# A change to a kernel

A Trainium2 kernel in Tile. Each change is traced through the code before it is run; then its result is given, and at the end why.

## The inputs

From the reference program:

~~~python
D_MODEL = 1024
BATCH = 1
SEQ = 1024
DEPTH = 1
MEM_LEN = 256
N_MIXERS = 4
GROUP_WIDTH = D_MODEL // N_MIXERS
N_HEADS = 4
HEAD_DIM = GROUP_WIDTH // N_HEADS
GLA_KEY_DIM = HEAD_DIM // 2
GLA_LOWRANK = 16
GLA_GATE_NORM = 16.0
GDN_CONV = 4
CHUNK = 64
ROPE_BASE = 10000.0
XATTN_HEADS = 4
XATTN_HEAD_DIM = D_MODEL // XATTN_HEADS
D_FF = 2816
FFN_CONV = 3
EPS = 1e-6
IN_SPLITS = (
    GROUP_WIDTH, GROUP_WIDTH, GROUP_WIDTH, GROUP_WIDTH,
    GROUP_WIDTH, GROUP_WIDTH, GROUP_WIDTH, N_HEADS, N_HEADS, GROUP_WIDTH,
    N_HEADS * GLA_KEY_DIM, N_HEADS * GLA_KEY_DIM, GROUP_WIDTH, GLA_LOWRANK, GROUP_WIDTH,
    GROUP_WIDTH, GROUP_WIDTH, GROUP_WIDTH, GROUP_WIDTH,
)
IN_WIDTH = sum(IN_SPLITS)
kernel_name = 'hybrid_parallel_heads_decoder'
~~~

The reference program's inputs, by name, type and shape:

~~~text
x: float32 [1, 1024, 1024]
mem: float32 [1, 256, 1024]
positions: int32 [1, 1024]
mix_norm_w: float32 [1, 1024]
w_in: float32 [1, 1024, 3864]
gdn_conv_w: float32 [1, 4, 768]
gdn_a_log: float32 [1, 4]
gdn_dt_bias: float32 [1, 4]
gdn_norm_w: float32 [1, 64]
gla_gk_up: float32 [1, 16, 128]
gla_gk_bias: float32 [1, 128]
gla_norm_w: float32 [1, 64]
hgrn_lb_logits: float32 [1, 256]
hgrn_norm_w: float32 [1, 64]
w_out: float32 [1, 1024, 1024]
xattn_norm_w: float32 [1, 1024]
mem_norm_w: float32 [1024]
xattn_wq: float32 [1, 1024, 1024]
xattn_wk: float32 [1, 1024, 1024]
xattn_wv: float32 [1, 1024, 1024]
xattn_wo: float32 [1, 1024, 1024]
ffn_norm_w: float32 [1, 1024]
ffn_up: float32 [1, 1024, 5632]
ffn_conv_w: float32 [1, 3, 5632]
ffn_down: float32 [1, 2816, 1024]
final_norm_w: float32 [1024]
~~~

## The kernel

This version passes the check below. Parts that the changes do not touch are left out, as marked.

~~~python
import math
from contextlib import ExitStack
import numpy as np
import concourse.bass as bass
import concourse.tile as tile
from concourse import bass_utils, mybir
F32 = mybir.dt.float32
F32R = mybir.dt.float32r
I32 = mybir.dt.int32
AF = mybir.ActivationFunctionType
ALU = mybir.AluOpType
AX = mybir.AxisListType
PSUM = bass.MemoryType.PSUM
DRAM = bass.MemoryType.DRAM
P = 128
T = 1024
D = 1024
NK = 8
# ... lines 19 to 21 left out
HD = 64
EPS = 1e-6
# ... lines 24 to 26 left out
def _consts():
    parts = []
    at = 0
    def add(name, a):
        nonlocal at
        a = np.asarray(a, np.float32).reshape(P, -1)
        _COLS[name] = (at, at + a.shape[1])
        at += a.shape[1]
        parts.append(a)
# ... lines 36 to 78 left out
def tt(e, out, a, b, op):
    e.tensor_tensor(out=out, in0=a, in1=b, op=op)
def setup(K, tc, ctx, consts):
    nc = K.nc = tc.nc
    K.tc = tc
    K.cp = ctx.enter_context(tc.tile_pool(name="cpool", bufs=1, reuse_waits="tile"))
    K.dp = ctx.enter_context(tc.tile_pool(name="dpool", bufs=1, space=DRAM))
    ci = K.cp.tile([P, P], F32, name="id")
    nc.sync.dma_start(out=ci, in_=consts[:, 0:P])
    ones = K.cp.tile([P, P], F32, name="ones")
    nc.gpsimd.memset(ones, 1.0)
    K.eps = K.cp.tile([P, 1], F32, name="eps")
    nc.gpsimd.memset(K.eps, EPS)
    K.mixers = ExitStack()
    K.mc = K.mixers.enter_context(tc.tile_pool(name="mc", bufs=1, side="right", reuse_waits="tile"))
    ct = K.mc.tile([P, NCONST - P], F32, name="consts")
    own = {"id": ci, "ones": ones}
    K.c = lambda n: own[n] if n in own else ct[:, _COLS[n][0] - P:_COLS[n][1] - P]
    K.load_consts = lambda: nc.sync.dma_start(out=ct, in_=consts[:, P:])
def mx(K, name):
    return K.px.tile([P, 512], F32, tag="mx", name=name)
def mm(K, out, l, r, start=True, stop=True, **kw):
    K.nc.tensor.matmul(out, lhsT=l, rhs=r, start=start, stop=stop, **kw)
def rsqrt(K, out, x, scale):
    K.nc.scalar.activation(out, x, AF.Ln, bias=K.eps, scale=scale)
    K.nc.scalar.activation(out, out, AF.Exp, scale=-0.5)
def rsqrt_few(K, y, t, x, scale):
    V = K.nc.vector
    V.tensor_scalar(x, x, scale, EPS, op0=ALU.mult, op1=ALU.add)
    V.tensor_scalar(y.bitcast(I32), x.bitcast(I32), 1, None, op0=ALU.logical_shift_right)
    V.tensor_scalar(y.bitcast(I32), y.bitcast(I32), -1, 0x5F3759DF, op0=ALU.mult, op1=ALU.add)
    for _ in range(3):
        tt(V, t, y, y, ALU.mult)
        V.scalar_tensor_tensor(t, t, -0.5, x, op0=ALU.mult, op1=ALU.mult)
        V.scalar_tensor_tensor(y, t, 1.5, y, op0=ALU.add, op1=ALU.mult)
HT = [slice(0, 64), slice(64, 128)]
HN = [slice(64, 128), slice(0, 64)]
class Thread:
    def __init__(self, K, name, psum, pool, bufs):
        self.K, self.name, self.psum, self.pool, self.bufs = K, name, psum, pool, bufs
    def mx(self, name):
        return self.psum.tile([P, 512], F32, tag="mx", name=name)
    def tile(self, shape, tag, name=None, dt=F32):
        return self.pool.tile(shape, dt, tag=self.name + tag, name=name or tag, bufs=self.bufs.get(tag, 1))
# ... lines 123 to 133 left out
    ps = th.mx(name)
# ... lines 135 to 140 left out
    th.K.nc.sync.dma_start(out=t, in_=src.rearrange("a p t -> p a t")[:, :, g * GT:(g + 1) * GT])
# ... lines 142 to 145 left out
        th.K.nc.sync.dma_start(out=t[b * 32:b * 32 + 32],
                               in_=src[:, (b ^ 1) * 32:(b ^ 1) * 32 + 32, g * GT:(g + 1) * GT].rearrange("a p t -> p a t"))
# ... lines 148 to 153 left out
def output(th, ops, o, g, sums, gate=None):
    K = th.K
# ... lines 156 to 163 left out
        K.nc.sync.dma_start(out=t, in_=gate[g * GT:(g + 1) * GT, :].rearrange("(i t) c -> t i c", t=P))
        tt(K.nc.vector, y, ops, flat(t), ALU.mult)
    K.nc.sync.dma_start(out=o[g * GT:(g + 1) * GT, :].rearrange("(i t) c -> t i c", t=P),
                        in_=y.rearrange("p (i c) -> p i c", i=2))
# ... lines 168 to 171 left out
def out_product(th, st, mv, o, g, sums, order=range(8), gate=None):
    ops = th.mx("ops")
# ... lines 174 to 182 left out
    V, S_ = nc.vector, nc.scalar
# ... lines 184 to 191 left out
    for i, src in enumerate((alog, dtb)):
# ... lines 193 to 201 left out
    S_.activation(e, e, AF.Exp, scale=-1.0)
    V.tensor_scalar(d, e, 2.0, None, op0=ALU.add)
# ... lines 204 to 211 left out
    V.scalar_tensor_tensor(s, x, 0.0, s, op0=ALU.max, op1=ALU.add)
    V.tensor_scalar(s, s, al[:, 0:1], -1.0, op0=ALU.mult, op1=ALU.mult)
    for j in range(2):
        V.tensor_tensor_scan(gc[:, j, :], K.c("ones")[0:32, 0:C], s[:, j, :], 0.0, op0=ALU.mult, op1=ALU.add)
# ... lines 216 to 220 left out
    for c0, src, rows in ((0, gc, slice(0, 32)), (32, bb, slice(32, 64))):
# ... lines 222 to 243 left out
    G = K.nc.gpsimd
# ... lines 245 to 248 left out
def gdn_conv(K, G_, th, n, p, convw, done):
    nc = K.nc
    V, S_, G = nc.vector, nc.scalar, nc.gpsimd
# ... lines 252 to 257 left out
        ps = th.mx("nat")
# ... lines 259 to 284 left out
    def evac(hf, acc):
# ... lines 286 to 294 left out
        if n != "v":
            sq = th.tile([P, T], "sq")
            S_.square(sq, c_)
            sums = [th.mx("ss") for _ in range(2)]
# ... lines 299 to 311 left out
def gdn_solve(K, G_, th):
    nc = K.nc
    V, G = nc.vector, nc.gpsimd
# ... lines 315 to 332 left out
    for t, name in ((Tn, "dn"), (TT, "dt")):
        dd = K.dp.tile([2, 2, 32, 32, 32], F32, name=name)
# ... lines 335 to 341 left out
    for e in range(4):
# ... lines 343 to 345 left out
        for h in range(2):
            lo, hi = slice(h * 64, h * 64 + 32), slice(h * 64 + 32, h * 64 + 64)
# ... lines 348 to 357 left out
def gdn_scan(K, G_, th, done, o, sums, gate):
    nc = K.nc
    V, S_, G = nc.vector, nc.scalar, nc.gpsimd
    us = lambda t, g: t.rearrange("p (a n) -> p a n", a=2)[:, :, g * 4:g * 4 + 4]
    us4 = lambda t, g: bc(us(t, g), 3, C)
    def spread(g, at):
        t = th.tile([P, 2, 4, C], "gsp")
        for h in range(2):
            row = G_.dgc[h:h + 1].rearrange("o (a n) c -> o a n c", a=2)[:, :, g * 4:g * 4 + 4, :]
# ... lines 367 to 430 left out
        out_product(th, st, mv, o, g, sums, order=(7, 3, 6, 2, 5, 1, 4, 0), gate=gate)
        yield
def state_and_output(th, g, kn, F, carry, st, mv, o, sums, hist):
    K = th.K
# ... lines 435 to 455 left out
    V, S_ = nc.vector, nc.scalar
# ... lines 457 to 467 left out
    for i, (turn, add) in enumerate(((0.25, math.pi / 2), (0.0, 0.0))):
# ... lines 469 to 471 left out
        V.tensor_scalar(n, n, magic, magic, op0=ALU.add, op1=ALU.subtract)
# ... lines 473 to 486 left out
    V, S_, G = nc.vector, nc.scalar, nc.gpsimd
# ... lines 488 to 548 left out
def gated(K, ths, nh, load_q, load_k, load_f, zv, o, sums):
    nc = K.nc
    V, S_, G = nc.vector, nc.scalar, nc.gpsimd
# ... lines 552 to 556 left out
    block = [(a * 2 + n // 2) * nh for a, n in where]
# ... lines 558 to 567 left out
    def group(th, Qd, g):
# ... lines 569 to 605 left out
        for u, (a, n) in enumerate(where):
            for h in range(nh):
                x0 = (a * nh + h) * HD
# ... lines 609 to 624 left out
        ops = th.mx("ops")
        cells = [(u, a, n, h) for u, (a, n) in enumerate(where) for h in range(nh)]
        begun = set()
        for own in (True, False):
            for u, a, n, h in cells:
                x0 = (a * nh + h) * HD
                r = ops[half[u], n // 2 * 256 + x0:n // 2 * 256 + x0 + HD]
                if own:
                    mm(K, r, ST[half[u], block[u] + h, :], v[half[u], n // 2, x0:x0 + HD], half[u].start not in begun,
                       False, skip_group_check=True)
# ... lines 635 to 642 left out
        K.nc.sync.dma_start(out=dst.rearrange("p (a n) c -> p a (n c)", a=2),
                            in_=zq.rearrange("a p t -> p a t")[HT[h], :, g * GT:(g + 1) * GT])
# ... lines 645 to 648 left out
    V, S_ = nc.vector, nc.scalar
    for hf in range(2):
        sl = slice(hf * 512, hf * 512 + 512)
        ps = th.mx("lrp")
# ... lines 653 to 661 left out
        V.tensor_scalar(e, ny, 40.0, None, op0=ALU.min)
        S_.activation(e, e, AF.Exp)
        S_.activation(e, e, AF.Ln, bias=1.0)
        tt(V, e, e, ny, ALU.max)
        S_.activation(ny, e, AF.Exp, scale=-1.0 / 16)
# ... lines 667 to 669 left out
        K.nc.sync.dma_start(out=dst.rearrange("p n c -> p (n c)"), in_=zqk[0, h * 32:h * 32 + 32, g * GT:(g + 1) * GT])
    def load_k(th, g):
        t = th.tile([P, 4, C], "l1")
        K.nc.sync.dma_start(out=t.rearrange("p n c -> p (n c)"), in_=zqk[1, :, g * GT:(g + 1) * GT])
# ... lines 674 to 676 left out
    at, left = 0, list(enumerate(chains))
# ... lines 678 to 694 left out
class Pool:
    def __init__(self, pool, bufs):
        self.pool, self.bufs = pool, bufs
    def tile(self, shape, dt, tag, name):
        return self.pool.tile(shape, dt, tag=tag, name=name, bufs=self.bufs.get(tag, 1))
def split(K, src, hi, lo, g=None, eng=None):
    nc = K.nc
    if g is None:
        nc.scalar.copy(hi, src)
        tt(nc.vector, lo, src, hi.bitcast(F32), ALU.subtract)
    else:
        nc.scalar.mul(hi, src, g)
        nc.vector.scalar_tensor_tensor(lo, src, g, hi.bitcast(F32), op0=ALU.mult, op1=ALU.subtract)
class Split:
    def __init__(self, hi, lo):
        self.hi, self.lo = hi, lo
    def __getitem__(self, k):
        return Split(self.hi[k], self.lo[k])
def weights(K, shape, loads):
    raw = K.wp.tile([P] + shape, F32, tag="raw", bufs=2, name="raw")
    loads(raw)
    s = Split(*(K.wp.tile([P] + shape, F32R, tag=n, bufs=K.wbufs, name=n) for n in ("whi", "wlo")))
    split(K, raw, s.hi, s.lo)
    return s
def wcols(K, w, c0):
    def loads(raw):
        K.nc.sync.dma_start(out=raw, in_=w[:, c0:c0 + P].rearrange("(k p) n -> p k n", p=P))
    return weights(K, [NK, P], loads)
def mm3(K, outs, w, xs, first, last):
    nc = K.nc
    for o, x in zip(outs, xs):
        nc.tensor.matmul(o, lhsT=w.hi, rhs=x.hi, start=first, stop=False)
        nc.tensor.matmul(o, lhsT=w.hi, rhs=x.lo, start=False, stop=False)
    for o, x in zip(outs, xs):
        nc.tensor.matmul(o, lhsT=w.lo, rhs=x.hi, start=False, stop=last)
def project(K, w, xs, evac, name):
    for hf in range(len(xs[0])):
        acc = K.pm.tile([P, 512], F32, tag="mm", name=name)
# ... lines 733 to 735 left out
def wrows(K, w, c0, n=256):
    parts = []
    for kh in range(2):
        def loads(raw):
            K.nc.sync.dma_start(out=raw, in_=w[kh * 512:kh * 512 + 512, c0:c0 + n].rearrange("(k p) n -> p k n", p=P))
        parts.append(weights(K, [4, n], loads))
    return parts
def project_nat(K, ws, xs, evac, name, each=2):
    n = ws[0].hi.shape[2]
    for j in range(len(xs) // each):
        acc = K.pm.tile([P, 512], F32, tag="mm", name=name)[:, 0:each * n].rearrange("p (t n) -> p t n", n=n)
        for t in range(each):
            for k in range(NK):
                mm3(K, [acc[:, t, :]], xs[each * j + t][k], [ws[k // 4][:, k % 4, :]], k == 0, k == NK - 1)
# ... lines 750 to 759 left out
               pool.tile([P, NK, 512], F32R, tag="h", name=f"hl{hf}")) for hf in range(2)]
    return [[t[hf][:, k, :] for hf in range(2)] for k in range(NK)]
def gained(K, t, ps, g, hi, lo):
    t = t[:, 0:g.shape[1] * ps.shape[2]].rearrange("p (n m) -> p n m", n=g.shape[1])
    tt(K.nc.vector, t, ps, bc(g, 2, ps.shape[2]), ALU.mult)
    K.nc.scalar.copy(hi, t)
    tt(K.nc.gpsimd, lo, t, hi.bitcast(F32), ALU.subtract)
# ... lines 767 to 773 stand in the diff
def start(K, sp, x, xT, h, gain, r8, rbc, banks):
    nc = K.nc
    s = sp.tile([P, 2, 8], F32, name="ssx")
    xs = []
    for i in range(8):
        t = sp.tile([P, D], F32, tag="x", bufs=4, name="x")
        nc.sync.dma_start(out=t, in_=x[i * P:(i + 1) * P, :])
        xs.append(t)
    for i in range(8):
        st = sp.tile([P, NK, P], F32, tag="st", bufs=2, name="st")
        for kh in range(2):
            ks = slice(kh * 4, kh * 4 + 4)
# ... lines 786 to 790 left out
            gained(K, sp.tile([P, 512], F32, tag="gd", bufs=2, name="gd"), ps, gain[:, ks], d.hi, d.lo)
            nc.scalar.copy(st[:, ks], ps)
        nc.sync.dma_start(out=xT[i // 4][:, i % 4], in_=st)
        sq = sp.tile([P, D], F32, tag="sqn", name="sqn")
        nc.scalar.activation(sq, xs[i], AF.Square, accum_out=s[:, 0, i:i + 1])
        if i % 4 == 3:
            hf = i // 4
            e = slice(hf * 4, hf * 4 + 4)
            rsqrt_few(K, r8[:, e], s[:, 1, e], s[:, 0, e], 1.0 / D)
            spread_rows(K, sp, r8[:, e], 4, banks[0], rbc[hf])
def memory(K, sp, mem, wk, wv, gm, banks):
# ... lines 802 to 804 left out
    ms = [sp.tile([P, D], F32, name=f"m{i}") for i in range(2)]
    for i, m in enumerate(ms):
        nc.sync.dma_start(out=m, in_=mem[i * P:(i + 1) * P, :])
    first = wcols(K, wk, 0)
    K.load_consts()
    for i, m in enumerate(ms):
        for j in range(2):
# ... lines 812 to 815 left out
            gained(K, sp.tile([P, 512], F32, tag="gd", bufs=2, name="gd"), ps.rearrange("p (k t) -> p k t", t=P), gm[:, 4 * j:4 * j + 4], d.hi, d.lo)
        sq = sp.tile([P, D], F32, tag="sqn", name="sqn")
        nc.scalar.activation(sq, m, AF.Square, accum_out=s[:, 0, i:i + 1])
    r = s[:, 1]
    rsqrt_few(K, r, s[:, 2], s[:, 0], 1.0 / D)
    rb = sp.tile([P, 256], F32, name="rbm")
    spread_rows(K, sp, r, 2, banks[0], rb)
    res = []
    for w_, name in ((wk, "kd"), (wv, "vd")):
        dst = K.dp.tile([4, P, 512], F32, name=name)
        for j in range(4):
            ps = K.pm.tile([P, 512], F32, tag="mm", name="kps")
            for n in range(2):
                w = first if name == "kd" and j == n == 0 else wcols(K, w_, (2 * j + n) * P)
                for k in range(NK):
                    mm3(K, [ps[:, n * 256:n * 256 + 256]], w[:, k, :], [mT[:, k, :]], k == 0, k == NK - 1)
            t = sp.tile([P, 512], F32, tag="kv", bufs=3, name="kv")
            tt(nc.vector, pairs(t), pairs(ps), bc(rb, 1, 2), ALU.mult)
            nc.sync.dma_start(out=dst[j], in_=t)
        res.append(dst)
    return res
def two_heads(K, d, e):
    return weights(K, [4, 256], lambda raw: K.nc.sync.dma_start(
        out=raw, in_=d[2 * e:2 * e + 2].rearrange("h p (n m) -> p h n m", n=2)))
def values_out(K, pool, vd, wo, out):
    nc = K.nc
    for hd in range(4):
        if hd % 2 == 0:
            vs = two_heads(K, vd, hd // 2)
        for c in range(2):
            cs = slice(c * 512, (c + 1) * 512)
            w = weights(K, [2, 512], lambda raw: nc.sync.dma_start(
                out=raw, in_=wo[hd * 256:(hd + 1) * 256, cs].rearrange("(n p) c -> p n c", p=P)))
            for m in range(2):
                acc = K.pm.tile([P, 512], F32, tag="mm", name="vwo")
                for n in range(2):
                    mm3(K, [acc], vs[:, hd % 2 * 2 + n, m * P:(m + 1) * P], [w[:, n, :]], n == 0, n == 1)
                t = pool.tile([P, 2, 256], F32, tag="zev", bufs=3, name="zev")
                nc.scalar.copy(flat(t), acc)
                nc.sync.dma_start(out=out[(2 * hd + m) * P:(2 * hd + m + 1) * P, cs], in_=flat(t))
class Sums:
    def __init__(self, K, pool):
        self.K, self.pool = K, pool
        self.acc = [None, None]
    def add(self, hf, t):
        nc = self.K.nc
        sq = wide(self.pool, "sq")
        nc.scalar.square(sq, t)
        if self.acc[hf] is None:
            self.acc[hf] = wide(self.pool, f"acc{hf}")
# ... lines 866 to 890 stand in the diff
           gla_gk_up, gla_gk_bias, gla_norm_w, hgrn_lb_logits, hgrn_norm_w, w_out, xattn_norm_w, mem_norm_w,
           xattn_wq, xattn_wk, xattn_wv, xattn_wo, ffn_norm_w, ffn_up_w, ffn_conv_w, ffn_down, final_norm_w, out):
    ctx = ExitStack()
    K = Kern()
    with ctx:
        setup(K, tc, ctx, consts)
        nc = tc.nc
        V, S_, G = nc.vector, nc.scalar, nc.gpsimd
        x, mem, out = x[0], mem[0], out[0]
        ident = K.c("id")
        rbc = K.rbc = [K.mc.tile([P, 512], F32, name=f"rbc{hf}") for hf in range(2)]
        r8 = K.cp.tile([P, 8], F32, name="r8")
        psums = ExitStack()
        K.pm = psums.enter_context(tc.tile_pool(name="pm", bufs=2, space=PSUM, reuse_waits="tile"))
        pa, pb, pc = (psums.enter_context(tc.tile_pool(name="p" + n, bufs=2, space=PSUM, reuse_waits="tile")) for n in "abc")
        hps = ExitStack()
        h1p = hps.enter_context(tc.tile_pool(name="h1p", bufs=4, reuse_waits="tile"))
        wts = ExitStack()
        K.wp = wts.enter_context(tc.tile_pool(name="wp", bufs=1, reuse_waits="tile"))
        K.wbufs = 3
        xT = K.dp.tile([2, P, 4, NK, P], F32, name="xT")
        xp = new_x(h1p)
        with tc.tile_pool(name="sp", bufs=1, side="right", reuse_waits="tile") as sp:
            bank = lambda pool: (lambda name: pool.tile([P, 512], F32, tag="mx", name=name))
            cols = K.cp.tile([P, 80], F32, name="cols")
            at = {}
            def columns(c0, vectors):
                rows = sp.tile([64, P], F32, tag=f"rows{c0}", name="rows")
                n = 0
                for name, ap in vectors:
                    k = max(math.prod(ap.shape) // P, 1)
                    at[name] = (c0 + n, c0 + n + k)
                    dst = rows[n:n + k, :]
                    if math.prod(ap.shape) < P:
                        for j in range(2):
                            nc.sync.dma_start(out=dst[:, j * HD:(j + 1) * HD], in_=ap)
                    else:
                        flat_ap = ap if len(ap.shape) == 1 else ap.rearrange(
                            "a b -> (a b)" if len(ap.shape) == 2 else "a b c -> (a b c)")
                        nc.sync.dma_start(out=dst, in_=flat_ap.rearrange("(r c) -> r c", c=P))
                    n += k
                ps = bank(pc)("cols")
                nc.tensor.transpose(ps[:, 0:n], rows[0:n], ident[0:n, 0:n])
                V.tensor_copy(cols[:, c0:c0 + n], ps[:, 0:n])
            columns(0, [("mem", mem_norm_w), ("mix", mix_norm_w)])
            col = lambda name: cols[:, at[name][0]:at[name][1]]
            kd, vd = memory(K, sp, mem, xattn_wk[0], xattn_wv[0], col("mem"), [bank(pa), bank(pb)])
            start(K, sp, x, xT, xp, col("mix"), r8, rbc, [bank(pc), bank(pb)])
            columns(16, [("xattn", xattn_norm_w), ("ffn", ffn_norm_w), ("conv", gdn_conv_w), ("gkb", gla_gk_bias),
# ... lines 940 to 945 left out
        vod = K.dp.tile([D, D], F32, name="vod")
# ... lines 947 to 958 left out
        mp = phase.enter_context(tc.tile_pool(name="mp", bufs=1, side="right", reuse_waits="tile"))
        tB = Thread(K, "b", pb, mp, {"hist": 2})
        G_ = Kern()
        G_.tb = mp.tile([P, 32, C], F32, name="tb")
        G_.gb = mp.tile([P, 128], F32, name="gb")
        sums = mp.tile([P, 4, 8, 4], F32, name="sums")
# ... lines 965 to 1006 left out
        with tc.tile_pool(name="gp", bufs=1, side="right", reuse_waits="tile") as gp:
# ... lines 1008 to 1039 left out
        with tc.tile_pool(name="gq", bufs=1, side="right", reuse_waits="tile") as gq:
# ... lines 1041 to 1053 left out
            for m, name in enumerate(("gdn_n", "gla_n", "hgrn_n")):
                V.tensor_copy(gains[:, 2 * m:2 * m + 2], col(name).to_broadcast([P, 2]))
            om = []
            rs = gq.tile([P, 2, 4, 8, 4], F32, name="rs")
            def heads_rstd(m):
                rsqrt_few(K, *(t.rearrange("p m i h -> p (m i h)") for t in (rs[:, 0, m], rs[:, 1, m], sums[:, m])), 1.0 / HD)
            heads_rstd(slice(0, 1))
            heads_rstd(slice(3, 4))
            def gated_out(m):
                def evac(j, acc, t):
                    scaled(t, acc, 2 * j, AF.Silu)
                    o_ = tA.tile([P, 2, 256], ("R", "E", "kt", "bv", "ldk", "ldq")[(m + 4 * j) % 6], "oev")
                    nc.sync.dma_start(out=o_, in_=tokens(o_d[m], j, GT))
                    if m in (0, 3):
                        o4 = o_.rearrange("p i (h x) -> p i h x", x=HD)
                        tt(G, o4, o4, bc(rs[:, 0, m, 2 * j:2 * j + 2], 3, HD), ALU.mult)
# ... lines 1070 to 1073 left out
                    ps = tA.mx("ot")
# ... lines 1075 to 1079 left out
                    split(K, ps.rearrange("p (i k t) -> p i k t", i=2, k=2), d.hi, d.lo)
                return evac
            values_out(K, mp, vd, xattn_wo[0], vod)
            for m, c0 in ((3, 3608), (2, 2584), (0, 768)):
                if m == 0:
                    om = new_x(h1p)
                nat_proj(c0, f"g{m}", gated_out(m))
            heads_rstd(slice(1, 3))
            for i in range(8):
# ... lines 1089 to 1092 left out
                tt(V, t4, t4, bc(rs[:, 0, 1:3, i], 3, HD), ALU.mult)
                for e in range(2):
                    ps = (tB, tC)[e].mx("pt")
# ... lines 1096 to 1098 left out
                    gained(K, (tB, tC)[e].tile([P, 512], "v", "gd"), ps[:, 0:3 * P].rearrange("p (k t) -> p k t", t=P),
                           gains[:, e * 3:e * 3 + 3], d.hi, d.lo)
        phase.close()
        K.mixers.close()
        psums.close()
        wts.close()
        wts2 = ExitStack()
        K.wp = wts2.enter_context(tc.tile_pool(name="wp2", bufs=1, reuse_waits="tile"))
        K.wbufs = 2
        K.pm = ctx.enter_context(tc.tile_pool(name="pm2", bufs=4, space=PSUM, reuse_waits="tile"))
# ... lines 1109 to 1116 stand in the diff
        r = ap_.tile([P, 8], F32, tag="r", name="r")
        xs = by_half(om)
        for hf in range(2):
            for k in range(NK):
                def evac(_, acc, k=k):
                    t = wide(ap_, "t")
                    nc.sync.dma_start(out=t.rearrange("p (i t) -> p i t", t=P), in_=xT[hf][:, :, k, :])
                    residual(K, t, acc, hT[0][k][:, hf * 512:(hf + 1) * 512], sums, hf)
# ... lines 1125 to 1137 stand in the diff
def residual(K, t, acc, dst, sums, hf):
    nc = K.nc
# ... lines 1140 to 1146 stand in the diff
        t = h1p.tile([P, 2, 4, 512], F32R, tag="h", name=name)
        return Split(t[:, 0], t[:, 1])
    def queries(hf, e):
        q = four("q")
        for n in range(4):
            def evac(_, acc):
                d = q[:, n]
                split(K, acc, d.hi, d.lo)
            project(K, wcols(K, wq, (4 * e + n) * P), [[hk[hf]] for hk in h], evac, "q")
        return q
    def scores(hf, e, q):
        for i in range(4):
            acc = K.pm.tile([P, 512], F32, tag="mm", name="sc")
# ... lines 1160 to 1164 left out
            sm = ap_.tile([P, 2, 2], F32, tag="sm", name="sm")
            a = pairs(acc)
            V.tensor_reduce(sm[:, 0], a, axis=AX.X, op=ALU.max, negate=True)
            V.tensor_scalar(sm[:, 0], sm[:, 0], ri, None, op0=ALU.mult)
            pr = pairs(wide(ap_, "pr"))
            for t in range(2):
                S_.activation(pr[:, t], a[:, t], AF.Exp, bias=sm[:, 0, t:t + 1], scale=ri,
                              accum_out=sm[:, 1, t:t + 1])
            V.reciprocal(sm[:, 1], sm[:, 1])
            for t in range(2):
                V.tensor_scalar(pr[:, t], pr[:, t], sm[:, 1, t:t + 1], None, op0=ALU.mult)
            ps = mx(K, "pT")
# ... lines 1177 to 1181 left out
            split(K, ps.rearrange("p (k t) -> p k t", t=P), d.hi, d.lo)
    def probabilities(name):
        pT.append(Split(*(hp2.tile([P, 4, NK, P], F32R, tag="h", name=name + n) for n in "hl")))
    pT = []
    q00 = queries(0, 0)
    ks = four("k")
    for hd in range(4):
        t = wide(ap_, "k")
        nc.sync.dma_start(out=t, in_=kd[hd])
        d = ks[:, hd]
        split(K, t, d.hi, d.lo)
# ... lines 1193 to 1202 left out
    sums = Sums(K, ap_)
    late = []
    xd = K.dp.tile([NK, P, 512], F32, name="xd")
    early = []
    for hf in range(2):
        cs = slice(hf * 512, (hf + 1) * 512)
        for k in range(NK):
            def evac(_, acc, k=k):
                t = wide(ap_, "t")
                nc.sync.dma_start(out=t, in_=hT[0][k][:, cs])
                residual(K, t, acc, hT[1][k][:, cs], sums, hf)
# ... lines 1214 to 1226 stand in the diff
                d = early[-1][:, k % 4]
                split(K, t, d.hi, d.lo)
    def rest(blocks):
        t1, t2, t3, n4, b22 = blocks
        G = nc.gpsimd
        ts = []
        for k in range(4):
            x0 = wide(ap_, "x0")
            nc.sync.dma_start(out=x0, in_=xd[k])
            lo, hi = late[k], late[4 + k]
# ... lines 1237 to 1254 stand in the diff
def product(K, acc, w, x, begin):
    for k in range(4):
        o = dict(skip_group_check=True)
        a, b = w[:, k], x[:, k]
        K.nc.tensor.matmul(acc, lhsT=a.hi, rhs=b.hi, start=begin and k == 0, stop=False, **o)
# ... lines 1260 to 1265 stand in the diff
    early, rest = prep
# ... lines 1267 to 1278 stand in the diff
        def block(pool, name):
            t = pool.tile([P, 2, 4, 512], F32R, tag="h", name=name)
            return Split(t[:, 0], t[:, 1])
        def columns(n):
            raw = wp.tile([P, NK, P], F32, tag="raw", name="raw")
# ... lines 1284 to 1388 stand in the diff
    with ExitStack() as ctx:
        bp = Pool(ctx.enter_context(K.tc.tile_pool(name="bp", bufs=1, reuse_waits="tile")),
                  {"u": 8, "rh": 4, "hs": 13, "rd": 4, "ds": 13, "res": 2, "ss": 3})
        u2 = [bp.tile([P, 512], F32, tag="u", name="u2") for _ in range(4)]
        acc_o = bp.tile([P, 8, D], F32, tag="out", name="out")
        wbc = bp.tile([P, D], F32, tag="wbc", name="wbc")
        nc.sync.dma_start(out=wbc, in_=final_w.rearrange("(a d) -> a d", a=1).to_broadcast([P, D]))
        def right(i, j):
            rows = lambda r, c: down[r * P:(r + 1) * P, c * 512:(c + 1) * 512]
            return (rows(2 * j, 0), rows(2 * j + 1, 0), rows(2 * j + 1, 1), dd[3][j], dd[0][j], dd[1][j], dd[2][j])[i]
        def operand(src, raw, tag, eng):
            r = bp.tile([P, 512], F32, tag=raw, name=raw)
            nc.sync.dma_start(out=r, in_=src)
            t = bp.tile([P, 2, 512], F32R, tag=tag, name=tag)
# ... lines 1403 to 1419 stand in the diff
                    t = bp.tile([P, 512], F32, tag="res", name="res")
                    nc.sync.dma_start(out=t, in_=hT[k][:, hf * 512:(hf + 1) * 512])
                    ps = mx(K, "res")
                    for i in range(4):
                        nc.tensor.transpose(ps[:, i * P:(i + 1) * P], t[:, i * P:(i + 1) * P], K.c("id"))
                    S_.copy(acc_o[:, hf * 4:hf * 4 + 4, k * P:(k + 1) * P], ps.rearrange("p (i c) -> p i c", c=P))
        sums = {}
        def squares(i, ch):
            if i not in sums:
                sums[i] = bp.tile([P, 4], F32, tag=f"ss{i}", name="ss")
            d = acc_o[:, i, ch * 512:(ch + 1) * 512]
            sq = bp.tile([P, 512], F32, tag="res", name="sq")
            S_.activation(sq, d, AF.Square, accum_out=sums[i][:, ch:ch + 1])
            tt(G, d, d, wbc[:, ch * 512:(ch + 1) * 512], ALU.mult)
        def finish(i):
            ss = sums[i]
            tt(V, ss[:, 0:1], ss[:, 0:1], ss[:, 1:2], ALU.add)
            rsqrt_few(K, ss[:, 2:3], ss[:, 3:4], ss[:, 0:1], 1.0 / D)
            for ch in range(2):
                cs = slice(ch * 512, ch * 512 + 512)
                d = acc_o[:, i, cs]
                if ch:
                    S_.mul(d, d, ss[:, 2:3])
                else:
                    V.tensor_scalar(d, d, ss[:, 2:3], None, op0=ALU.mult)
# ... lines 1445 to 1452 stand in the diff
        b = four(K.px, "mx")
        prod(5, b, True)
        for i in range(4):
            tt(V, u2[i], u2[i], b[i], ALU.add)
        prod(1, a, False)
        for i in range(4):
            tt(V, quarter(i, 0, 0), quarter(i, 0, 0), a[i], ALU.add)
            squares(i, 0)
            tt(G, quarter(i, 0, 1), quarter(i, 0, 1), u2[i], ALU.add)
            tt(G, quarter(i, 1, 0), quarter(i, 1, 0), u2[i], ALU.add)
        b = four(K.px, "mx")
        prod(6, b, True)
        u3 = [bp.tile([P, 512], F32, tag="u", name="u3") for _ in range(4)]
        for i in range(4):
            tt(V, u3[i], u2[i], b[i], ALU.add)
            tt(G, quarter(i, 1, 1), quarter(i, 1, 1), u3[i], ALU.add)
        a = four(K.pm, "mm")
        prod(4, a, True)
        for i in range(4):
            tt(V, quarter(i, 1, 1), quarter(i, 1, 1), a[i], ALU.add)
            squares(4 + i, 1)
        prod(3, b, False)
        for i in range(4):
            tt(V, quarter(i, 1, 0), quarter(i, 1, 0), b[i], ALU.add)
            squares(4 + i, 0)
            finish(4 + i)
# ... lines 1479 to 1485 stand in the diff
_INS = ["x", "mem", "positions", "mix_norm_w", "w_in", "gdn_conv_w", "gdn_a_log", "gdn_dt_bias", "gdn_norm_w",
        "gla_gk_up", "gla_gk_bias", "gla_norm_w", "hgrn_lb_logits", "hgrn_norm_w", "w_out", "xattn_norm_w",
        "mem_norm_w", "xattn_wq", "xattn_wk", "xattn_wv", "xattn_wo", "ffn_norm_w", "ffn_up", "ffn_conv_w",
        "ffn_down", "final_norm_w"]
def kernel(**inputs):
    import concourse.bacc as bacc
    from concourse.bass_utils import run_bass_kernel_spmd
    nc = bacc.Bacc("TRN2", target_bir_lowering=False, num_devices=1)
    arrays, args = {}, []
    for name in ["consts"] + _INS:
        a = _consts() if name == "consts" else np.ascontiguousarray(inputs[name])
        arrays[f"in_{name}"] = a
        args.append(nc.dram_tensor(f"in_{name}", a.shape, mybir.dt.from_np(a.dtype), kind="ExternalInput").ap())
    args.append(nc.dram_tensor("out_h", (1, T, D), F32, kind="ExternalOutput").ap())
# ... lines 1500 to 1503 left out
~~~

## The check

Each version is built for the chip and then run in the instruction-level simulator with its race detector on. The run must end, and the outputs must be finite and agree with the reference within bounds. A version can fail by a data race, a semaphore race, a deadlock, NaN or inf, wrong values, a read of memory that it has not written, or a refusal by the build. The simulator fills memory that was never written with NaN and refuses most reads of bytes that still belong to an earlier tile. Tile gives a tile its slot at its first write; tiles of one tag take their slots in the order in which the code first writes them, while other ready work may be reordered; a deadlock over slots is found when the kernel is built.

## Change 1, to the kernel above

~~~diff
--- before.py
+++ after.py
@@ -767,7 +767,7 @@
 def spread_rows(K, pool, r, n, bank, dst):
     ps = bank("rb")
     for j in range(n):
-        dg = pool.tile([P, P], F32, tag="dg", bufs=2, name="dg")
+        dg = pool.tile([P, P], F32, tag="dg", bufs=1, name="dg")
         K.nc.vector.tensor_scalar(dg, K.c("id"), r[:, j:j + 1], None, op0=ALU.mult)
         mm(K, ps[:, j * P:(j + 1) * P], K.c("ones"), dg)
     K.nc.vector.tensor_copy(dst, ps[:, 0:n * P])
@@ -866,25 +866,16 @@
             nc.gpsimd.tensor_copy(self.acc[hf], sq)
         else:
             tt(nc.gpsimd, self.acc[hf], self.acc[hf], sq, ALU.add)
-    def rstd(self, hf, rbc):
-        K = self.K
-        V = K.nc.vector
-        ps = mx(K, "rps")
-        mm(K, ps, K.c("ones"), self.acc[hf])
-        rsqrt(K, rbc, ps, 1.0 / D)
-        a = self.acc[hf]
-        V.tensor_scalar(a, ps, 1.0 / D, EPS, op0=ALU.mult, op1=ALU.add)
-        t = wide(self.pool, "nt")
-        tt(V, t, rbc, rbc, ALU.mult)
-        tt(V, t, t, a, ALU.mult)
-        V.tensor_scalar(t, t, -0.5, 1.5, op0=ALU.mult, op1=ALU.add)
-        tt(V, rbc, rbc, t, ALU.mult)
+    def rstd(self, hf, rbc, pool):
+        r = pool.tile([P, 4], F32, "r4", "r4")
+        self.rstd_nat(hf, r)
+        spread_rows(self.K, pool.pool, r, 4, lambda name: mx(self.K, name), rbc)
     def rstd_nat(self, hf, r):
         K = self.K
         ps = mx(K, "rps")
         for i in range(4):
             mm(K, ps[:, i:i + 1], self.acc[hf][:, i * P:(i + 1) * P], K.c("ones")[:, 0:1])
-        s = self.pool.tile([P, 2, 4], F32, tag="rs", name="rs")
+        s = self.pool.tile([P, 2, 4], F32, tag="rsq", name="rsq")
         K.nc.vector.tensor_copy(s[:, 0], ps[:, 0:4])
         rsqrt_few(K, r, s[:, 1], s[:, 0], 1.0 / D)
 def hybrid(tc, consts, x, mem, positions, mix_norm_w, w_in, gdn_conv_w, gdn_a_log, gdn_dt_bias, gdn_norm_w,
@@ -1109,8 +1100,9 @@
         K.px = ctx.enter_context(tc.tile_pool(name="px", bufs=4, space=PSUM, reuse_waits="tile"))
         att, att2 = ExitStack(), ExitStack()
         ap_ = Pool(att.enter_context(tc.tile_pool(name="att", bufs=1, side="right", reuse_waits="tile")),
-                   {"w": 19, "sm": 4})
+                   {"w": 20, "sm": 4})
         hp2 = att2.enter_context(tc.tile_pool(name="h2p", bufs=4, side="right", reuse_waits="tile"))
+        xw = Pool(att2.enter_context(tc.tile_pool(name="xw", bufs=1, side="right", reuse_waits="tile")), {"w": 6, "dg": 2, "rs": 2})
         h = new_h(hp2)
         hT = [K.dp.tile([NK, P, T], F32, name=f"hT{i}") for i in range(2)]
         sums = Sums(K, ap_)
@@ -1125,13 +1117,15 @@
                     split(K, t, h[k][hf].hi, h[k][hf].lo, gx[:, k:k + 1])
                 project(K, wcols(K, w_out[0], k * P), [[o[hf]] for o in xs], evac, "wout")
             sums.rstd_nat(hf, r[:, hf * 4:hf * 4 + 4])
-        prep = cross_attention(K, ap_, h1p, hp2, h, r, xattn_wq[0], kd, vod, hT, col("ffn"))
+        dd = [K.dp.tile([11, P, 512], F32, name=f"dd{i}") for i in range(4)]
+        prep = cross_attention(K, ap_, xw, h1p, hp2, h, r, xattn_wq[0], kd, vod, hT, col("ffn"),
+                               lambda j: right_sums(K, xw, ffn_down[0], dd, j))
         att2.close()
         wts2.close()
-        down_ops = ffn_up(K, ap_, h1p, prep, ffn_up_w[0], ffn_conv_w, ffn_down[0])
+        hd, begun = ffn_up(K, ap_, h1p, prep, ffn_up_w[0], ffn_conv_w, ffn_down[0])
         att.close()
         hps.close()
-        ffn_down_(K, down_ops, ffn_down[0], hT[1], final_norm_w, out)
+        ffn_down_(K, (hd, dd), begun, ffn_down[0], hT[1], final_norm_w, out)
 WIDE = 514
 def wide(pool, name, n=512):
     return pool.tile([P, WIDE], F32, tag="w", name=name)[:, 0:n]
@@ -1140,7 +1134,18 @@
     tt(nc.vector, t, acc, t, ALU.add)
     nc.sync.dma_start(out=dst, in_=t)
     sums.add(hf, t)
-def cross_attention(K, ap_, h1p, hp2, h, r, wq, kd, vod, hT, gain):
+def right_sums(K, pool, down, dd, j):
+    nc = K.nc
+    ts = []
+    for row, c in ((2 * j, 0), (2 * j, 1), (2 * j + 1, 1), (2 * j + 1, 0)):
+        t = wide(pool, "rs")
+        nc.sync.dma_start(out=t, in_=down[row * P:(row + 1) * P, c * 512:(c + 1) * 512])
+        ts.append(t)
+    b11, b12, b22, b21 = ts
+    for i, (d, a, b) in enumerate(((b11, b12, b11), (b12, b22, b12), (b22, b22, b11), (b21, b21, b22))):
+        tt(nc.gpsimd, d, a, b, ALU.subtract)
+        nc.sync.dma_start(out=dd[(0, 2, 1, 3)[i]][j], in_=d)
+def cross_attention(K, ap_, xw, h1p, hp2, h, r, wq, kd, vod, hT, gain, aside):
     nc = K.nc
     V, S_ = nc.vector, nc.scalar
     def four(name):
@@ -1214,13 +1219,15 @@
                 if hf:
                     late.append(t)
             project(K, wcols(K, vod, k * P), [[x[hf]] for x in xs], evac, "wo")
+            if hf == 0 or k < 3:
+                aside(hf * 8 + k)
         rb = wide(ap_, "rb")
-        sums.rstd(hf, rb)
+        sums.rstd(hf, rb, xw)
         if hf == 0:
             for k in range(NK):
                 if k % 4 == 0:
                     early.append(four("x"))
-                t = wide(ap_, "x0")
+                t = wide(xw, "x0")
                 nc.sync.dma_start(out=t, in_=hT[1][k][:, cs])
                 V.scalar_tensor_tensor(t, t, gain[:, k:k + 1], rb, op0=ALU.mult, op1=ALU.mult)
                 nc.sync.dma_start(out=xd[k], in_=t)
@@ -1237,18 +1244,20 @@
             for j, t in ((k, lo), (4 + k, hi)):
                 V.scalar_tensor_tensor(t, t, gain[:, j:j + 1], rb, op0=ALU.mult, op1=ALU.mult)
             tt(V, x0, lo, x0, ALU.subtract)
-            split(K, x0, t1[:, k].hi, t1[:, k].lo)
-            tt(V, x0, hi, x0, ALU.subtract)
-            split(K, x0, t2[:, k].hi, t2[:, k].lo)
-            ts.append(x0)
+            x2 = wide(ap_, "x2")
+            tt(V, x2, hi, x0, ALU.subtract)
+            split(K, x2, t2[:, k].hi, t2[:, k].lo)
+            ts.append((x0, x2))
         for k in range(4):
             tt(G, late[k], late[4 + k], late[k], ALU.subtract)
             split(K, late[k], t3[:, k].hi, t3[:, k].lo)
         for k in range(4):
-            x2 = wide(ap_, "x2")
-            nc.sync.dma_start(out=x2, in_=xd[4 + k])
-            tt(G, x2, x2, ts[k], ALU.subtract)
-            split(K, x2, n4[:, k].hi, n4[:, k].lo)
+            split(K, ts[k][0], t1[:, k].hi, t1[:, k].lo)
+        for k in range(4):
+            x4 = wide(ap_, "x4")
+            nc.sync.dma_start(out=x4, in_=xd[4 + k])
+            tt(G, x4, x4, ts[k][1], ALU.subtract)
+            split(K, x4, n4[:, k].hi, n4[:, k].lo)
         for k in range(4):
             split(K, late[4 + k], b22[:, k].hi, b22[:, k].lo)
     return early, rest
@@ -1260,6 +1269,7 @@
         K.nc.tensor.matmul(acc, lhsT=a.hi, rhs=b.lo, start=False, stop=False, **o)
         K.nc.tensor.matmul(acc, lhsT=a.lo, rhs=b.hi, start=False, stop=k == 3, **o)
 LEAD = 3
+FIRST = 4
 def ffn_up(K, ap_, h1p, prep, up, conv_w, down):
     nc = K.nc
     V, S_, G = nc.vector, nc.scalar, nc.gpsimd
@@ -1267,12 +1277,12 @@
     with ExitStack() as ctx:
         x2p = ctx.enter_context(K.tc.tile_pool(name="x2p", bufs=3, side="right", reuse_waits="tile"))
         wp = Pool(ctx.enter_context(K.tc.tile_pool(name="wp3", bufs=1, reuse_waits="tile")),
-                  {"raw": 3, "ws": 7, "s": 2, "dc": 4})
+                  {"raw": 3, "ws8": 4, "s": 2})
         taps = wp.tile([P, 3, 44], F32, tag="taps", name="taps")
         cw = conv_w[0].rearrange("t (n c) -> t n c", c=P)
         ps = mx(K, "tp")
         for j in range(3):
-            rw = wp.tile([P, 512], F32, tag="dc", name="rw")[0:44, 0:P]
+            rw = wide(ap_, "rw")[0:44, 0:P]
             nc.sync.dma_start(out=rw, in_=cw[j])
             nc.tensor.transpose(ps[:, j * 44:j * 44 + 44], rw, K.c("id")[0:44, 0:44])
         V.tensor_copy(taps, ps[:, 0:132].rearrange("p (t n) -> p t n", t=3))
@@ -1284,105 +1294,115 @@
             nc.sync.dma_start(out=raw, in_=up[:, n * P:(n + 1) * P].rearrange("(k p) n -> p k n", p=P))
             return raw
         def parts(src):
-            t = wp.tile([P, 2, 4, P], F32R, tag="ws", name="ws")
+            n = src.shape[1]
+            t = wp.tile([P, 2, n, P], F32R, tag=f"ws{n}", name="ws")
             d = Split(t[:, 0], t[:, 1])
             split(K, src, d.hi, d.lo)
             return d
+        def bank(name):
+            return K.pm.tile([P, 512], F32, tag="mm", name=name)
         def lead(f):
-            g = columns(f)
-            acc = mx(K, "p12")
-            product(K, acc, parts(g[:, 0:4]), early[0], True)
+            w = parts(columns(f))
+            acc = bank("p12")
+            product(K, acc, w[:, 0:4], early[0], True)
             u = wide(ap_, "u2")
             S_.copy(u, acc)
-            product(K, acc, parts(g[:, 4:8]), early[1], False)
+            yield
+            product(K, acc, w[:, 4:8], early[1], False)
             z = wide(ap_, "zg0", WIDE)
             G.memset(z[:, 0:2], 0.0)
             S_.copy(z[:, 2:], acc)
-            return u, z
+            ahead.append((u, z))
         def conv(z, n, name):
-            u = wide(ap_, name)
+            u = mx(K, name)
             S_.mul(u, z[:, 2:514], taps[:, 2, n:n + 1])
             for j in (1, 0):
                 V.scalar_tensor_tensor(u, z[:, j:j + 512], taps[:, j, n:n + 1], u, op0=ALU.mult, op1=ALU.add)
             return u
-        def hidden(f, u2, zg0):
+        def hidden(f, u2, zg0, between):
             g, v = columns(f), columns(22 + f)
-            ws = {}
-            def total(name, a, b, op):
-                t = wp.tile([P, 4, P], F32, tag="s", name=name)
-                tt(G, t, a, b, op)
-                ws[name] = parts(t)
-                return t
-            s1 = total("s1", v[:, 0:4], v[:, 4:8], ALU.add)
-            s2 = total("s2", s1, g[:, 0:4], ALU.subtract)
-            acc = mx(K, "p6")
-            product(K, acc, ws["s2"], t2, True)
+            s1 = wp.tile([P, 4, P], F32, tag="s", name="s1")
+            tt(G, s1, v[:, 0:4], v[:, 4:8], ALU.add)
+            tt(G, v[:, 0:4], g[:, 0:4], v[:, 0:4], ALU.subtract)
+            tt(G, g[:, 0:4], s1, g[:, 0:4], ALU.subtract)
+            tt(G, g[:, 4:8], g[:, 4:8], g[:, 0:4], ALU.subtract)
+            ws24, ws3a, ws1 = parts(g), parts(v), parts(s1)
+            acc = bank("p6")
+            product(K, acc, ws24[:, 0:4], t2, True)
             tt(V, u2, u2, acc, ALU.add)
-            total("s3", g[:, 0:4], v[:, 0:4], ALU.subtract)
-            c = K.pm.tile([P, 512], F32, tag="mm", name="p74")
-            product(K, c, ws["s3"], t3, True)
+            c = bank("p74")
+            product(K, c, ws3a[:, 0:4], t3, True)
             u3 = wide(ap_, "u3")
             tt(V, u3, u2, c, ALU.add)
-            d = K.pm.tile([P, 512], F32, tag="mm", name="p53")
-            product(K, d, ws["s1"], t1, True)
+            d = bank("p53")
+            product(K, d, ws1, t1, True)
             zv0, zv1, zg1 = (wide(ap_, n, WIDE) for n in ("zv0", "zv1", "zg1"))
             tt(V, zv1[:, 2:], u3, d, ALU.add)
+            next(between, None)
             G.memset(zv0[:, 0:2], 0.0)
-            total("s4", g[:, 4:8], s2, ALU.subtract)
-            product(K, c, parts(v[:, 4:8]), n4, False)
+            product(K, c, ws3a[:, 4:8], n4, False)
             tt(V, zv0[:, 2:], u2, c, ALU.add)
             S_.copy(zv1[:, 0:2], zv0[:, 512:514])
-            product(K, d, ws["s4"], b22, False)
+            product(K, d, ws24[:, 4:8], b22, False)
             tt(V, zg1[:, 2:], u2, d, ALU.add)
             S_.copy(zg1[:, 0:2], zg0[:, 512:514])
+            next(between, None)
             res = []
             for zg, zv in ((zg0, zv0), (zg1, zv1)):
                 a, b = conv(zg, f, "ug"), conv(zv, 22 + f, "uv")
-                S_.activation(a, a, AF.Silu)
-                tt(V, a, a, b, ALU.mult)
-                res.append(a)
+                t = wide(ap_, "hid")
+                S_.activation(t, a, AF.Silu)
+                tt(V, t, t, b, ALU.mult)
+                res.append(t)
             return res
         hd = [K.dp.tile([11, P, 512], F32, name=f"hd{i}") for i in range(7)]
-        dd = [K.dp.tile([11, P, 512], F32, name=f"dd{i}") for i in range(4)]
-        def left_sums(j, e, o):
+        def left_sums(j, e, o, eng):
             def out(i, t):
                 nc.sync.dma_start(out=hd[i][j], in_=t)
-            def total(i, a, b, op):
-                t = wp.tile([P, 512], F32, tag="dc", name="ls")
-                tt(G, t, a, b, op)
-                out(i, t)
-                return t
-            out(0, e[0]), out(1, o[0]), out(3, o[1])
-            total(6, e[0], e[1], ALU.subtract)
-            s1 = total(4, e[1], o[1], ALU.add)
-            s2 = total(5, s1, e[0], ALU.subtract)
-            total(2, o[0], s2, ALU.subtract)
-        def right_sums(j):
-            ts = []
-            for row, c in ((2 * j, 0), (2 * j, 1), (2 * j + 1, 1), (2 * j + 1, 0)):
-                t = wp.tile([P, 512], F32, tag="dc", name="rs")
-                nc.sync.dma_start(out=t, in_=down[row * P:(row + 1) * P, c * 512:(c + 1) * 512])
-                ts.append(t)
-            b11, b12, b22, b21 = ts
-            for i, (d, a, b) in enumerate(((b11, b12, b11), (b12, b22, b12), (b22, b22, b11), (b21, b21, b22))):
-                tt(G, d, a, b, ALU.subtract)
-                nc.sync.dma_start(out=dd[(0, 2, 1, 3)[i]][j], in_=d)
-        ahead = [lead(f) for f in range(LEAD)]
+            out(1, o[0]), out(3, o[1])
+            s3 = wide(ap_, "ls")
+            tt(eng, s3, e[0], e[1], ALU.subtract)
+            out(6, s3)
+            tt(eng, e[1], e[1], o[1], ALU.add)
+            out(4, e[1])
+            tt(eng, e[0], e[1], e[0], ALU.subtract)
+            out(5, e[0])
+            tt(eng, o[0], o[0], e[0], ALU.subtract)
+            out(2, o[0])
+        ahead = []
+        for f in range(LEAD):
+            list(lead(f))
         t2, t1 = block(h1p, "t2"), block(h1p, "t1")
         t3, n4, b22 = (block(x2p, n) for n in ("t3", "n4", "b22"))
         rest((t1, t2, t3, n4, b22))
         even = None
         for f in range(22):
-            res = hidden(f, *ahead.pop(0))
-            if f + LEAD < 22:
-                ahead.append(lead(f + LEAD))
+            res = hidden(f, *ahead.pop(0), lead(f + LEAD) if f + LEAD < 22 else iter(()))
             if f % 2 == 0:
                 even = res
-                right_sums(f // 2)
-            else:
-                left_sums(f // 2, even, res)
-    return hd, dd
-def ffn_down_(K, ops, down, hT, final_w, out):
+                nc.sync.dma_start(out=hd[0][f // 2], in_=res[0])
+            if f == 20:
+                first = []
+                hs, ds = block(h1p, "hs"), block(h1p, "ds")
+                for j in range(FIRST):
+                    for src, d in ((hd[0][j], hs), (down[2 * j * P:(2 * j + 1) * P, 0:512], ds)):
+                        t = wide(ap_, "op")
+                        nc.sync.dma_start(out=t, in_=src)
+                        split(K, t, d.hi[:, j], d.lo[:, j])
+                    first.append((hs[:, j], ds[:, j]))
+            if f % 2:
+                left_sums(f // 2, even, res, G if f < 21 else V)
+        begun = [bank("dn") for _ in range(4)]
+        for j, (h, d) in enumerate(first):
+            for i, a in enumerate(begun):
+                down_step(K, a, h, d, slice(i * P, i * P + P), j == 0, False)
+    return hd, begun
+def down_step(K, acc, h, d, ts, begin, last):
+    o = dict(skip_group_check=True)
+    K.nc.tensor.matmul(acc, lhsT=h.hi[:, ts], rhs=d.hi, start=begin, stop=False, **o)
+    K.nc.tensor.matmul(acc, lhsT=h.hi[:, ts], rhs=d.lo, start=False, stop=False, **o)
+    K.nc.tensor.matmul(acc, lhsT=h.lo[:, ts], rhs=d.hi, start=False, stop=last, **o)
+def ffn_down_(K, ops, a, down, hT, final_w, out):
     nc = K.nc
     V, S_, G = nc.vector, nc.scalar, nc.gpsimd
     hd, dd = ops
@@ -1403,17 +1423,12 @@
             S_.copy(t[:, 0], r)
             tt(eng, t[:, 1], r, t[:, 0].bitcast(F32), ALU.subtract)
             return Split(t[:, 0], t[:, 1])
-        def add(acc, h, d, ts, begin, last):
-            o = dict(skip_group_check=True)
-            nc.tensor.matmul(acc, lhsT=h.hi[:, ts], rhs=d.hi, start=begin, stop=False, **o)
-            nc.tensor.matmul(acc, lhsT=h.hi[:, ts], rhs=d.lo, start=False, stop=False, **o)
-            nc.tensor.matmul(acc, lhsT=h.lo[:, ts], rhs=d.hi, start=False, stop=last, **o)
         tiles = [slice(i * P, i * P + P) for i in range(4)]
-        def prod(i, accs, begin):
-            for j in range(11):
+        def prod(i, accs, begin, j0=0):
+            for j in range(j0, 11):
                 h, d = operand(hd[i][j], "rh", "hs", V), operand(right(i, j), "rd", "ds", G)
                 for a, ts in zip(accs, tiles):
-                    add(a, h, d, ts, begin and j == 0, j == 10)
+                    down_step(K, a, h, d, ts, begin and j == 0, j == 10)
         def residual_in():
             for hf in range(2):
                 for k in range(NK):
@@ -1445,8 +1460,7 @@
                 nc.sync.dma_start(out=out[i * P:(i + 1) * P, cs], in_=d)
         quarter = lambda i, h, c: acc_o[:, 4 * h + i, c * 512:(c + 1) * 512]
         four = lambda pool, tag: [pool.tile([P, 512], F32, tag=tag, name="dn") for _ in range(4)]
-        a = four(K.pm, "mm")
-        prod(0, a, True)
+        prod(0, a, False, FIRST)
         for i in range(4):
             S_.copy(u2[i], a[i])
         residual_in()
@@ -1479,7 +1493,7 @@
         ops = [(operand(hd[2][j], "rh", "hs", V), operand(right(2, j), "rd", "ds", G)) for j in range(11)]
         for i in range(4):
             for j, (h, d) in enumerate(ops):
-                add(a[i], h, d, tiles[i], False, j == 10)
+                down_step(K, a[i], h, d, tiles[i], False, j == 10)
             tt(V, quarter(i, 0, 1), quarter(i, 0, 1), a[i], ALU.add)
             squares(i, 1)
             finish(i)
~~~

### Trace

1. The hunks, in order.
 - `spread_rows`: tag "dg" goes from 2 slots to 1.
 - `Sums.rstd`: now calls `rstd_nat`, then `spread_rows` through `pool.pool`; the `rs` tag becomes `rsq`.
 - Driver: "w" 19→20, new pool `xw` (w 6) in `att2`, `dd` moved out, new argument `aside`.
 - `right_sums` moves to cross attention; x0 moves to `xw`.
 - `rest`: separate x0, x2, x4 tiles, with the t1 splits later.
 - `ffn_up`: tags ws8/ws4, banks from `K.pm`, `lead` as a generator, `conv` in PSUM, in-place weight sums and left sums, first four steps of product 0 started early in `begun`.
 - `ffn_down_`: takes `begun` and starts product 0 at j=4.

2. `dg` with one slot: VectorE writes dg, the PE reads it, VectorE writes the next. No dg needs two alive, so the cost is serialisation only. The four matmuls each start in one bank on disjoint columns. The Trainium skill's PSUM page says that `first_mm` clears bits and not data, so finished columns stay. Closed.

3. `rstd`: `pool.tile([P, 4], F32, "r4", "r4")` matches `Pool.tile(shape, dt, tag, name)`. `rstd_nat` puts the sum for token i*128+p in `ps[p, i]`; `rsqrt_few` fills all four columns of r before `r[:, j:j+1]` is read. ones.T @ diag(r) gives r[n] on every partition, so `rb` has the old meaning. `K.c("id")` and `K.c("ones")` come from `own` in cpool, so `K.mixers.close()` does not take them. `r.bitcast` on a whole tile has a precedent in `hi.bitcast(F32)` with weight tiles.

4. `right_sums`: j runs over 0..7 (hf=0), then 8, 9, 10 (hf=1, k<3): all eleven. The last row is 2*10+1=21, ending at 2816. The subtraction chain and the destinations `(0, 2, 1, 3)` are unchanged. Four tiles against six `xw` slots, each released after its DMA; x0 takes one at a time. `dd` is a DRAM tile written here and read in `ffn_down_`, so Tile tracks the order.

5. Space in cross attention, in bytes per partition, rounding to 32:
 - h1p 65536, hp2 65536, wp2 6×4096=24576: 155648.
 - ap_ w 20×2080=41600, `xw` w 6×2080=12480: 209728.
 - cpool printed (512+512+32+32+320)=1408: 211136.
 - dg 512, r4 32, sm 128, r 32, rsq 32: 211872.

 The limit is about 208 KiB (taken here as 212992), leaving 1120. The `"dg": 2` entry has no effect, since `spread_rows` uses the raw pool with bufs=1. Left-out lines could add small tiles; on the printed lines it fits.

6. Space in `ffn_up`: h1p 65536, ap_ w 41600, x2p 49152, raw 12288, ws8 4×8192=32768, ws4 4096, s 4096, taps 544, cpool 1408, small ap_ tiles 224: 211712. Of 212992, that leaves 1280. `xw`, hp2 and wp2 are closed before.

7. Slots of "w" in `rest`. Entering: late 8, rb 1, three leads with u and z 6, so 15. Then x0[0], x2[0], x0[1], x2[1], x0[2] make 20. x2[2] is the 21st. Is it a deadlock? x0 and x2 are kept for the t1 and n4 stages, later in the code, and the lead tiles are kept for `hidden`. But late[0] ends at `split(K, late[k], t3[:, k].hi, t3[:, k].lo)`, which needs only late[0] and late[4] scaled, the reads of k=0 done, and a t3 slot in x2p (three slots, t3 first). None of this waits for x2[2]. The scaling of all eight late tiles needs only rb and no new slot, so rb is released too. late[1..3] follow: late[3] needs x0[3], whose slot rb or an earlier late tile supplies. Demand at the peak is 23 and rb with late[0..3] gives back 5. Other ready work may be reordered ahead of a write that lacks a slot, so no cycle forms.

8. Values in `rest`: before, t1 = lo−x0, t2 = hi−t1, n4 = xd[4+k]−t2. Now x0 holds t1, x2 holds t2, and x4 subtracts `ts[k][1]` = t2. Equal. First writes in h1p are t2 then t1, in two slots besides early[0] and early[1].

9. `hidden` sums: s1=v0+v1; v0 becomes g0−v0 (old s3, g0 still original); g0 becomes s1−g0 (old s2); g1 becomes g1−s2 (old s4). `ws24[:, 0:4]` with t2, `ws3a[:, 0:4]` with t3, ws1 with t1, `ws3a[:, 4:8]` (v1 untouched) with n4, `ws24[:, 4:8]` with b22: all five pairs as before.

10. `lead` as a generator: the first `next` runs to `yield`, the second appends to `ahead`. f=0 pops entry 0 and appends lead 3; f=18 appends lead 21; f=19..21 get `iter(())` with the default None and use the remaining three. Good.

11. PSUM. `K.pm` has four banks: p6, p74, p53 and the lead's p12. p6 is freed by the u2 add before the next trip. c and d are read midway and accumulated into later with begin False; each owns its bank, so no other group clears its bits, and the hardware allows a synchronised read midway. `conv` uses `mx`: ug, uv twice, four px banks. `S_.mul` writes fp32. `scalar_tensor_tensor` has z in SBUF and u in PSUM; `tt(V, t, t, b)` has one PSUM input. The Trainium skill's PSUM page allows at most one PSUM tensor input to VectorE, so these are legal. No GpSimd operand is in PSUM.

12. "w" in an odd trip: current u2, zg0 (2), two other leads (4), u3 and three z (4), new lead (2), even res (2), hid (2), ls (1): 17 of 20. wp: ws8 has four slots for ws24, ws3a and the lead's w; ws4 has one, freed by product d. The holders counted stay within the slots.

13. `left_sums`: hd[0] is sent at the even trip before e[0] is overwritten; hd[1], hd[3] are sent before o[0] changes. 6=e0−e1, 4=e1+o1, 5=that−e0, 2=o0−that: as before. In-place overwrites follow the DMA reads by Tile's WAR tracking.

14. `begun`: at f=20, hs and ds need two h1p slots. early's last reader is lead 21 during f=18, so both are free; t1 and t2 keep theirs for f=21. hd[0][0..3] were written at f=0, 2, 4, 6. `down[2 * j * P:...]` equals `right(0, j)`. Starts at j=0 in each of four banks, then `prod(0, a, False, FIRST)` adds j=4..10. The pm2 pool lives in ctx and the banks stay held, so the bits remain set. The later `prod(1, a, False)` is unchanged; `b` uses px.

15. Weighing: no arithmetic or lifetime fault was found. The riskiest new access is the write of x2[2] with all 20 slots taken, closed by the split of late[0] into t3. The narrow space totals (1120 and 1280 bytes) are the other exposure. The forecast is a pass.

Verdict before the run: it passes the check (chance of passing: 77 in 100).

### Result

The version passed the check. It also gave the right result on a Trainium2 chip.

## Why change 1 passed

A near version was refused by the build:

~~~text
ValueError: Not enough space for pool "xw" with 13.21875 kb per partition, max_allocated=0 in MemoryType.SB. There was 13.0625 kb per partition left
  Pool allocated at kernel.py:1105
  line 1515, in kernel: hybrid(tc, *args)
  line 886, in hybrid: with ctx:
~~~

From that version to this one:

~~~diff
--- before.py
+++ after.py
@@ -768,5 +768,5 @@
     ps = bank("rb")
     for j in range(n):
-        dg = pool.tile([P, P], F32, tag="dg", bufs=2, name="dg")
+        dg = pool.tile([P, P], F32, tag="dg", bufs=1, name="dg")
         K.nc.vector.tensor_scalar(dg, K.c("id"), r[:, j:j + 1], None, op0=ALU.mult)
         mm(K, ps[:, j * P:(j + 1) * P], K.c("ones"), dg)
~~~

The place that the build message shows to be tight is the new SBUF pool `xw`, opened while `h1p`, `hp2`, `wp2` and the 20 "w" slots of `ap_` are all held. The line that keeps it inside is `dg = pool.tile([P, P], F32, tag="dg", bufs=1, name="dg")`. The new `rstd` calls `spread_rows` with `pool.pool`, the raw pool, so this `bufs` counts and the entry `"dg": 2` of the `xw` dictionary is bypassed.

The rule comes from the message: a pool must fit in what is left. Six "w" slots take 6×2080 = 12480 bytes, `r4` takes 32, and each `dg` 512. With two `dg` the sum is 13536 bytes, exactly 13.21875 kb, against 13376 bytes (13.0625 kb) left. With one it is 13024, which fits with 352 bytes over.

One `dg` is also sound. Each is written by `tensor_scalar`, read by one matmul, and then needed no more; Tile orders the next write after that read. The matmuls write separate 128-column ranges of one bank, and the Trainium skill's PSUM page says that `first_mm` clears bits and not data, so earlier columns survive until the copy.

The near version's later stages were not run, because the build stopped at the pool.

The trace in hindsight. Step 5 decided it: it summed the phase that holds `xw`, with one `dg`, and found it fits.

Step 5, "leaving 1120": the message gives 13376 − 13024 = 352 bytes. The gap of 768 bytes is held outside the printed lines, if the limit is 208 KiB; the step did warn of left-out tiles.

Step 6, "small ap_ tiles 224": the printed ones are `sm` 128, `r` 32 and `rsq` 32, so 192, a total of 211680 and about 1,100 left.

Step 15 repeats "1120 and 1280 bytes" and names x2[2] as the riskiest access; the near run points to the space of `xw`.

The pass settles that the 21st "w" tile in `rest` makes no deadlock; that step leaned on scheduling freedom.

To carry over. When a change opens a new SBUF pool beside nearly full ones and passes it to a shared helper, count the helper's own tags with the `bufs` written in the helper, since a wrapper's dictionary may be bypassed.
